# A change to a kernel

A Trainium2 kernel in raw Bass for eight cores. Each change is traced through the code before it is run; then its result is given, and at the end why.

## The inputs

From the reference program:

~~~python
D_MODEL = 1024
BATCH = 8
SEQ = 2048
DEPTH = 2
DEC_BATCH = 8
DEC_SEQ = 64
PAST_LEN = 2048
CHUNK = 64
EPS = 1e-6
N_BRANCH = 3
POOL_WINDOWS = (2, 4, 8, 16)
POOL_GROUPS = 4
POOL_GW = D_MODEL // 8
D_A = POOL_GROUPS * POOL_GW
POOL_HIST = 16 - 1
SGU_LEN = 128
SGU_GROUPS = 4
D_B = D_MODEL // 2
SGU_GW = D_B // SGU_GROUPS
GLA_HEADS = 4
GLA_DK = D_MODEL // 2 // GLA_HEADS
GLA_DV = D_MODEL // GLA_HEADS
D_CK = GLA_HEADS * GLA_DK
D_CV = GLA_HEADS * GLA_DV
GLA_RANK = 16
GLA_NORMALIZER = 16.0
GLA_BLOCK = CHUNK // 4
SPLIT_SIZES = (D_A, D_A, D_B, D_B, D_B, D_CK, D_CK, D_CV, D_CV, GLA_RANK, N_BRANCH * D_MODEL)
D_IN = 2 * D_A + 3 * D_B + 2 * D_CK + 2 * D_CV + GLA_RANK + N_BRANCH * D_MODEL
def setup_inputs(seed: int = 0) -> dict:
    key = jax.random.key(seed)
    ks = jax.random.split(key, 26)
    nrm = lambda k, shape, s: jax.random.normal(k, shape, jnp.float32) * s
    D = D_MODEL
    return {
        "x_prompt": nrm(ks[0], (BATCH, SEQ, D), 1.0),
        "x_sample": nrm(ks[1], (DEC_BATCH, DEC_SEQ, D), 1.0),
        "state_pool": nrm(ks[2], (DEPTH, DEC_BATCH, POOL_HIST, D_A), 1.0),
        "state_gla": nrm(ks[3], (DEPTH, DEC_BATCH, GLA_HEADS, GLA_DK, GLA_DV), 1.0),
        "c_prompt": nrm(ks[4], (BATCH, D), 1.0),
        "c_sample": nrm(ks[5], (DEC_BATCH, D), 1.0),
        "ada_w": nrm(ks[6], (DEPTH, D, 3 * D), 0.3 * D ** -0.5),
        "ada_b": nrm(ks[7], (DEPTH, 3 * D), 0.1),
        "pre_norm_g": 1.0 + nrm(ks[8], (DEPTH, D), 0.05),
        "post_norm_g": 1.0 + nrm(ks[9], (DEPTH, D), 0.05),
        "w_in": nrm(ks[10], (DEPTH, D, D_IN), D ** -0.5),
        "pool_w": nrm(ks[11], (DEPTH, POOL_GROUPS, POOL_GW, POOL_GW), POOL_GW ** -0.5),
        "pool_scale": 1.0 + nrm(ks[12], (DEPTH, D_A), 0.1),
        "sgu_norm_g": 1.0 + nrm(ks[13], (DEPTH, D_B), 0.05),
        "sgu_w": nrm(ks[14], (DEPTH, SGU_GROUPS, SGU_LEN, SGU_LEN), SGU_LEN ** -0.5),
        "sgu_b": 1.0 + nrm(ks[15], (DEPTH, SGU_GROUPS, SGU_LEN), 0.1),
        "gla_wa2": nrm(ks[16], (DEPTH, GLA_RANK, D_CK), GLA_RANK ** -0.5),
        "gla_ba": nrm(ks[17], (DEPTH, D_CK), 0.1),
        "gla_norm_g": 1.0 + nrm(ks[18], (DEPTH, GLA_DV), 0.05),
        "w_oa": nrm(ks[19], (DEPTH, D_A, D), D_A ** -0.5),
        "w_ob": nrm(ks[20], (DEPTH, D_B, D), D_B ** -0.5),
        "w_oc": nrm(ks[21], (DEPTH, D_CV, D), D_CV ** -0.5),
        "w_out": nrm(ks[22], (DEPTH, D, D), D ** -0.5),
    }
~~~

## The kernel

This version passes the check below. Parts that the changes do not touch are left out, as marked.

~~~python
import numpy as np
from contextlib import ExitStack
import concourse.bass as bass
import concourse.mybir as mybir
from concourse.bass_utils import run_bass_kernel_spmd
F32 = mybir.dt.float32
BF16 = mybir.dt.bfloat16
AF = mybir.ActivationFunctionType
ALU = mybir.AluOpType
D = 1024
TP = 2048
TS = 64
NT = TP + TS
DEPTH = 2
# ... lines 15 to 21 left out
NTILE = 17
TILES = [(t * 128, 128) for t in range(16)] + [(TP, TS)]
BLOCKS = [(0, 512, (0, 1, 2, 3)), (512, 512, (4, 5, 6, 7)), (1024, 512, (8, 9, 10, 11)),
          (1536, 512, (12, 13, 14, 15)), (TP, TS, (16,))]
HT_O = 0
YC_O = HT_O + 8 * NT * 2
MT_O = YC_O + 16 * NT * 2
CO_O = MT_O + 8 * NT * 2
WA_O = CO_O + 14336
SC_O = WA_O + 51200
EX_O = SC_O + 10240
ARENA_B = EX_O + 8192
def esize(dt):
    return 4 if dt == F32 else 2
class Region:
    def __init__(self, arena, start, end):
        self.arena, self.p, self.end = arena, start, end
    def __call__(self, shape, dt):
        n = 1
        for s in shape[1:]:
            n *= s
        nbytes = (n * esize(dt) + 31) // 32 * 32
        assert self.p + nbytes <= self.end, (self.p, nbytes, self.end)
        v = self.arena[:, self.p // 4:(self.p + nbytes) // 4]
        if dt != F32:
            v = v.bitcast(dt)
        v = v[:, 0:n]
        if len(shape) == 3:
            v = v.rearrange("p (a b) -> p a b", b=shape[2])
        elif len(shape) == 4:
            v = v.rearrange("p (a b c) -> p a b c", b=shape[2], c=shape[3])
        self.p += nbytes
        return v[0:shape[0]] if shape[0] < 128 else v
K8 = 8192
def weight_plan():
# ... lines 57 to 87 stand in the diff
    w(1, "u", 4 * K8, K8, ("M.full.p", 0, 7, 4, 2))
    w(1, "gb", 0 * K8, K8, ("O.full", 0, 16, 1))
# ... lines 90 to 100 left out
def emit_program(table):
# ... lines 102 to 106 left out
    xin = din("xin", [NT, D])
# ... lines 108 to 110 left out
    ada_w = din("ada_w", [DEPTH, D, 3 * D])
    ada_b = din("ada_b", [DEPTH, 3 * D])
    pre_g = din("pre_g", [DEPTH, D])
    post_g = din("post_g", [DEPTH, D])
# ... lines 115 to 136 left out
    with ExitStack() as es:
        arena = es.enter_context(nc.sbuf_tensor("arena", [128, ARENA_B // 4], F32))
        banks = [es.enter_context(nc.psum_tensor(f"bank{i}", [128, 512], F32)) for i in range(8)]
# ... lines 140 to 145 left out
        def ev(name, *key):
            s = sem(name)
            count[name] += 1
            table[key] = (name, count[name])
            return s, 1
        def evd(name, *key):
            s = sem(name)
            count[name] += 16
            table[key] = (name, count[name])
            return s, 16
        def at(*key):
            name, n = table.get(key, ("first_pass", 0))
            return sem(name), n
        def pbf(b):
            return banks[b][:, :].bitcast(BF16)
        def resident(o, k):
            return Region(arena, o, ARENA_B)([128, k, NT], BF16)
        hT, ycat, mT = resident(HT_O, 8), resident(YC_O, 16), resident(MT_O, 8)
        rc = Region(arena, CO_O, WA_O)
        ident_f = rc([128, 128], F32)
        ident_b = rc([128, 128], BF16)
        masku = rc([128, 128], F32)
# ... lines 168 to 173 stand in the diff
        sgug_bc = rc([128, 512], F32)
        glag_bc = rc([128, 256], F32)
# ... lines 176 to 178 left out
        e16 = rc([128, 1], F32)
        modcs = [rc([128, 24, 2], F32) for _ in range(2)]
# ... lines 181 to 200 stand in the diff
        tA = [r([128, 512], F32) for _ in range(2)]
# ... lines 202 to 221 left out
        vb = [r([128, 1024], BF16) for _ in range(2)]
# ... lines 223 to 230 left out
        Sb = r([128, 4, 256], BF16)
# ... lines 232 to 238 stand in the diff
        gsg = [r([128, 512], F32) for _ in range(3)]
# ... lines 240 to 246 left out
        xnb1 = [r([128, 1024], BF16) for _ in range(2)]
        tmod1 = r([128, 8, 128], F32)
        junk1 = r([128, 1024], BF16)
        r = Region(arena, SC_O, EX_O)
# ... lines 251 to 264 stand in the diff
                W[l, name] = f[:, 0:4096].rearrange("p (k n) -> p k n", n=256)
# ... lines 266 to 272 left out
        def fill(pe, of, key, until):
            b = ring[of][turn[of] % len(ring[of])]
            turn[of] += 1
            if b in emptied:
                pe.wait_ge(*at(*emptied[b]))
            emptied[b] = until
            bank_of[key] = b
            return b
        def bank(*key):
            return bank_of[key]
        def mm8(pe, out, lhs, rhs, n=8):
            for k in range(n):
                ins = pe.matmul(out, lhsT=lhs(k), rhs=rhs(k), start=(k == 0), stop=(k == n - 1))
            return ins
        def steps(n, order):
            for step in range(n + max(order)):
                for s in order:
# ... lines 290 to 296 stand in the diff
            bi, h = divmod(u, 4)
            return (bi, h) + BLOCKS[bi]
# ... lines 299 to 305 stand in the diff
            pe.wait_ge(*at("k.ident"))
            pe.wait_ge(*at("crow.silu"))
            b = fill(pe, "main", ("crow",), ("scT",))
            for k in range(8):
# ... lines 310 to 339 stand in the diff
            pe.wait_ge(*at("P0.xn", l, t))
            b = fill(pe, "main", ("tp", l, t), ("P0.md1", l, t))
            pv = pbf(b).rearrange("p (k t) -> p k t", t=128)
            for k in range(8):
                ins = pe.transpose(out=pv[:, k, 0:R], in_=xn[0:R, k * 128:(k + 1) * 128], identity=ident_b[0:R, 0:R])
            ins.then_inc(*ev("pe_P0", "P0.full", l, t))
        def pe_A(pe, l):
            wa, wg = W[l, "a"], W[l, "ga"]
            for _, s, it in steps(20, (2, 0)):
# ... lines 349 to 353 left out
                if s == 0:
# ... lines 355 to 368 left out
                    if it == 0:
                        pe.wait_ge(*at("w", l, "ga"))
# ... lines 371 to 376 stand in the diff
            bi, g = AORD[it // 4], it % 4
            c0, Wd, tl = BLOCKS[bi]
# ... lines 379 to 391 left out
        def pe_B(pe, l):
            wv, wu, wg = W[l, "vb"], W[l, "u"], W[l, "gb"]
            pe.wait_ge(*at("w", l, "vb"))
            for t in range(NTILE):
                c0, R = TILES[t]
                b = fill(pe, "main", ("B.v", l, t), ("B.vn", l, t) if t < 16 else ("B.vs", l))
                mm8(pe, banks[b][0:R, :], lambda k: hT[:, k, c0:c0 + R], lambda k: wv[:, k, :]).then_inc(
# ... lines 399 to 404 stand in the diff
            for it in range(20):
                bi, g = divmod(it, 4)
                c0, Wd, tl = BLOCKS[bi]
# ... lines 408 to 431 left out
        def pe_C(pe, l):
# ... lines 433 to 437 left out
            for s in range(-6, NTILE + 1):
# ... lines 439 to 501 left out
                if 0 <= s - 1 < NTILE:
# ... lines 503 to 506 left out
                    for c in range(8):
                        ins = pe.transpose(out=o[:, c, 0:R], in_=ycb[(s - 1) % 2][0:R, c * 128:(c + 1) * 128],
                                           identity=ident_b[0:R, 0:R])
                    ins.then_inc(*ev("pe_C", "C.full.y", l, s - 1))
            turn["main"] = turn["six"] % 6
            for it in range(20):
# ... lines 513 to 519 stand in the diff
            for dm in range(8):
                dp, dd = divmod(dm, 2)
# ... lines 522 to 525 left out
                for bi, (c0, Wd, tl) in enumerate(BLOCKS):
# ... lines 527 to 530 left out
                    if dm == 0:
                        pe.wait_ge(*at("G.y", l, 1, 4 * bi + 3))
                    for i in range(3):
                        b = fill(pe, "main", ("M.p", l, dm, bi, i), ("M.mul", l, dm, bi, i))
# ... lines 535 to 540 stand in the diff
            for _, s, t in steps(NTILE, OSTG if l == 0 else OSTG[5:]):
# ... lines 542 to 554 left out
                elif s == 2:
                    pe.wait_ge(*at("M.out", l, 7, min(t // 4, 4)))
                    for hf in range(2):
                        b = fill(pe, "main", ("O", l, t, hf), ("O.t", l, t, hf))
                        mm8(pe, banks[b][0:R, :], lambda k: mT[:, k, c0:c0 + R],
# ... lines 560 to 570 stand in the diff
                pe_C(pe, l)
                pe_M(pe, l)
                pe_O(pe, l)
# ... lines 574 to 587 stand in the diff
                           accum_out=P0[l][3][t % 4][0:R, 0:1]).then_inc(*ev("act_P0", "P0.sq", l, t))
        def act_nrm(act, l, t):
            c0, R = TILES[t]
            xa = xt[t % 8] if l == 0 else xo[t % NXO]
            sa = P0[l][3][t % 4]
            act.wait_ge(*at("P0.ms", l, t))
            act.activation(out=sa[0:R, 2:3], in_=sa[0:R, 1:2], func=AF.Ln, bias=epsc[0:R, :]).then_inc(
                *ev("act_P0", "P0.ln", l, t))
            act.wait_ge(*at("P0.ln", l, t))
            act.activation(out=sa[0:R, 2:3], in_=sa[0:R, 2:3], func=AF.Exp, scale=-0.5).then_inc(
                *ev("act_P0", "P0.rstd", l, t))
            act.wait_ge(*at("P0.rstd", l, t))
            if t >= 2:
                act.wait_ge(*at("P0.full", l, t - 2))
# ... lines 602 to 610 stand in the diff
                    continue
                bi, g = AORD[it // 4], it % 4
                c0, Wd, tl = BLOCKS[bi]
                if s == 0:
# ... lines 615 to 620 left out
                    act.activation(out=ab[:, 16:16 + Wd], in_=banks[bank("A.a", l, it)][:, 0:Wd],
                                   func=AF.Copy).then_inc(*ev("act_A", "A.copied", l, it))
                    act.wait_ge(*at("A.full.g", l, it))
                    if it >= 4:
# ... lines 625 to 630 stand in the diff
                        act.wait_ge(*at("A.pool", l, 4))
                    act.activation(out=orow[0:15, :], in_=banks[bank("A.o", l, bi)][0:15, :], func=AF.Copy).then_inc(
# ... lines 633 to 760 left out
        def act_O(act, l):
            act.wait_ge(*at("M.out", l, 7, 4))
            for _, s, t in steps(NTILE, OSTG if l == 0 else OSTG[5:]):
# ... lines 764 to 785 left out
                elif s == 2:
                    if t >= 5:
                        act.wait_ge(*at("O.t", l, t - 5, 1))
                    for hf in range(2):
# ... lines 790 to 792 left out
                        elif t > 0:
                            act.wait_ge(*at("O.sq", l, t - 1, 1))
                        act.activation(out=junko[0:R, :], in_=banks[bank("O", l, t, hf)][0:R, :], func=AF.Square,
# ... lines 796 to 806 stand in the diff
                act_C(act, l)
                act_M(act, l)
                act_O(act, l)
        def dve_setup(dve):
            dve.memset(ones_f, 1.0).then_inc(*ev("dve_setup", "ones"))
            dve.memset(epsc, EPS).then_inc(*ev("dve_setup", "ones"))
            dve.memset(onec, 1.0).then_inc(*ev("dve_setup", "ones"))
# ... lines 814 to 847 stand in the diff
            dve.wait_ge(*at("P0.sq", l, t))
            dve.tensor_scalar(out=sa[0:R, 1:2], in0=sa[0:R, 0:1], scalar1=1.0 / D, scalar2=None, op0=ALU.mult,
                              op1=ALU.bypass).then_inc(*ev("dve_P0", "P0.ms", l, t))
        def dve_md(dve, l, t):
            c0, R = TILES[t]
            sq = 0 if t < 16 else 1
            modc, tmod = modcs[l], P0[l][1]
            pv = pbf(bank("tp", l, t)).rearrange("p (k t) -> p k t", t=128)
            if t == 0:
                dve.wait_ge(*at("modc", l, 0))
            dve.wait_ge(*at("P0.full", l, t))
            if t >= 1:
                dve.wait_ge(*at("P0.hT", l, t - 1))
            dve.tensor_tensor(out=tmod[:, :, 0:R], in0=pv[:, :, 0:R],
                              in1=modc[:, 8:16, sq:sq + 1].broadcast_to([128, 8, R]), op=ALU.mult).then_inc(
                *ev("dve_P0", "P0.md1", l, t))
            dve.wait_ge(*at("P0.md1", l, t))
            dve.tensor_tensor(out=hT[:, :, c0:c0 + R], in0=tmod[:, :, 0:R],
                              in1=modc[:, 0:8, sq:sq + 1].broadcast_to([128, 8, R]), op=ALU.add).then_inc(
# ... lines 867 to 874 stand in the diff
                dve.wait_ge(*at("P0.full", 1, 16))
# ... lines 876 to 881 left out
            for _, s, it in steps(20, (2, 0)):
                if s is None:
                    continue
# ... lines 885 to 890 stand in the diff
                            dve.wait_ge(*at("A.full.h", l))
# ... lines 892 to 918 left out
                    if bi == 0:
                        dve.tensor_tensor(out=fx[:, 0:15], in0=src[:, 0:15], in1=invc[:, g * 16:g * 16 + 15],
                                          op=ALU.mult).then_inc(*ev("dve_A", "A.fx", l, it))
                        dve.wait_ge(*at("A.fx", l, it))
# ... lines 923 to 928 stand in the diff
                                             scalar=pscale[:, g:g + 1], in1=sga[it % 4][:, 0:Wd], op0=ALU.mult,
                                             op1=ALU.mult).then_inc(*ev("dve_A", "A.y", l, it))
        def dve_B(dve, l):
            dve.wait_ge(*at("small", l))
            for step, s, t in steps(NTILE, (1, 0)):
# ... lines 934 to 938 left out
                if s == 0:
# ... lines 940 to 942 left out
                    dve.bn_stats(out=st[0:R, 0:6], in_=pv[0:R, :]).then_inc(*ev("dve_B", "B.bn", l, t))
# ... lines 944 to 949 stand in the diff
                    if t == 16:
# ... lines 951 to 985 left out
            dve.tensor_tensor(out=yv, in0=yv, in1=banks[bank("G", l, hf, it)][:, 0:Wd], op=ALU.mult).then_inc(
                *ev("dve_G", "G.y", l, hf, it))
        def dve_C(dve, l):
# ... lines 989 to 1062 left out
                            *ev("dve_C", "C.yc", l, t, h))
            for it in range(20):
# ... lines 1065 to 1076 stand in the diff
                    for i in range(3):
# ... lines 1078 to 1085 left out
                        if i == 1:
                            dve.wait_ge(*at("M.mul", l, dm, bi, 1))
                            dve.tensor_tensor(out=tM[0][:, 0:Wd], in0=tM[0][:, 0:Wd], in1=tM[1][:, 0:Wd],
                                              op=ALU.add).then_inc(*ev("dve_M", "M.acc", l, dm, bi))
                    dve.wait_ge(*at("M.mul", l, dm, bi, 2))
# ... lines 1091 to 1096 stand in the diff
                if s is None:
# ... lines 1098 to 1102 left out
                elif s == 7:
                    dve_ms(dve, 1, t)
# ... lines 1105 to 1110 stand in the diff
                                *ev("dve_O", "O.idg", l, t))
                        dve.wait_ge(*at("O.G", l, t, 1))
# ... lines 1113 to 1120 left out
                elif s == 3:
# ... lines 1122 to 1125 left out
                    dve.tensor_scalar(out=sa[0:R, 3:4], in0=sa[0:R, 2:3], scalar1=1.0 / D, scalar2=None, op0=ALU.mult,
# ... lines 1127 to 1139 stand in the diff
                dve_C(dve, l)
# ... lines 1141 to 1177 left out
        def pool_C(pool, l):
            pool.wait_ge(*at("B.sgu", l))
            for s in range(-4, NTILE):
# ... lines 1181 to 1189 left out
                if 0 <= t < 15:
                    pool.wait_ge(*at("C.el", l, 4 * (t // 4) + 3))
                    for h in range(4):
                        pool.wait_ge(*at("C.T", l, t, h))
                        pool.tensor_scalar(out=Sb[:, h, :], in0=Tf[:, h, :], scalar1=elast[:, t, h:h + 1], scalar2=None,
                                           op0=ALU.mult).then_inc(*ev("pool_C", "C.S", l, t))
# ... lines 1196 to 1204 stand in the diff
                        *ev("pool_A", "A.carry", l, bi, g))
                    pool.tensor_copy(out=abuf[g][:, 0:16], in_=abuf[g][:, 512:528]).then_inc(
                        *ev("pool_A", "A.tail", l, bi, g))
        def pool_program(pool):
# ... lines 1209 to 1215 left out
            def load_to(l, name):
                while True:
                    e = WP[todo[0]]
                    load_weight(pool, e)
# ... lines 1220 to 1230 stand in the diff
                if l + 1 < DEPTH:
# ... lines 1232 to 1243 left out
        def sp_small(sp, l):
# ... lines 1245 to 1260 left out
            sp.dma_start(out=glag_bc, in_=gla_g[l].partition_broadcast(128)).then_inc(*evd("small", "small", l))
            if l == 0:
# ... lines 1263 to 1285 stand in the diff
                for bi in (4, 3):
# ... lines 1287 to 1294 left out
                sp.dma_start(out=o_gla[l, 0].rearrange("h d v -> d h v"), in_=Tf).then_inc(*evd("o_gla", "C.gla", l, 15))
                sp.wait_ge(*at("C.fin", l, 16))
# ... lines 1297 to 1303 stand in the diff
                for t in range(NTILE + lag):
# ... lines 1305 to 1345 left out
    table = {}
# ... lines 1347 to 1398 left out
~~~

## The check

Each version is built for the chip and then run in the instruction-level simulator with its race detector on. The run must end, and the outputs must be finite and agree with the reference within bounds. A version can fail by a data race, a semaphore race, a deadlock, NaN or inf, wrong values, a read of memory that it has not written, or a refusal by the build. The simulator fills memory that was never written with NaN and refuses most reads of bytes that still belong to an earlier tile.

## Change 1, to the kernel above

~~~diff
--- before.py
+++ after.py
@@ -57,31 +57,31 @@
     plan = []
     def w(l, name, off, size, *after):
         plan.append((l, name, off, size, after))
-    for c in range(6):
-        w(0, ("ada", c), c * K8, K8)
-    w(0, "a", 0 * K8, K8, ("ada.full", 0, 0))
-    w(0, "ga", 1 * K8, K8, ("ada.full", 0, 1))
-    w(0, "vb", 2 * K8, K8, ("ada.full", 0, 2))
-    w(0, "u", 3 * K8, K8, ("ada.full", 0, 3))
-    w(0, "gb", 4 * K8, K8, ("ada.full", 0, 4))
+    w(0, "a", 0 * K8, K8, ("adaw", 4))
+    w(0, "ga", 1 * K8, K8)
+    w(0, "vb", 2 * K8, K8)
+    w(0, "u", 3 * K8, K8)
+    w(0, "gb", 4 * K8, K8)
     w(0, "zl", 6 * K8, 2048, ("zeros",))
-    w(0, "q", 5 * K8, K8, ("ada.full", 0, 5))
+    w(0, "q", 5 * K8, K8)
     w(0, "k", 0 * K8, K8, ("A.full.a", 0, 19))
     w(0, "vc", 1 * K8, 2 * K8, ("A.full.g", 0, 19), ("B.full.v", 0, 16))
     w(0, ("gc", 0), 3 * K8, K8, ("B.full.u", 0, 19))
     w(0, ("gc", 1), 4 * K8, K8, ("B.full.g", 0, 19))
-    w(1, ("ada", 0), 5 * K8, K8, ("C.full.q", 0, 19))
-    w(1, ("ada", 1), 0 * K8, K8, ("C.full.k", 0, 19))
-    w(1, ("ada", 2), 1 * K8, K8, ("C.full.v", 0, 16, 1))
-    w(1, ("ada", 3), 2 * K8, K8, ("C.full.v", 0, 16, 1))
-    w(1, ("ada", 4), 5 * K8, K8, ("ada.full", 1, 0))
-    w(1, ("ada", 5), 0 * K8, K8, ("ada.full", 1, 1))
-    w(0, ("m", 0), 0, 20480, ("ada.full", 1, 5), ("ada.full", 1, 2), ("ada.full", 1, 3))
-    w(0, ("m", 1), 20480, 20480, ("ada.full", 1, 3), ("G.full", 0, 0, 19), ("G.full", 0, 1, 19))
+    w(0, ("m", 0), 0, 20480, ("C.full.k", 0, 19), ("C.full.v", 0, 16, 1))
+    w(0, ("m", 1), 20480, 20480, ("C.full.v", 0, 16, 1), ("G.full", 0, 0, 19), ("G.full", 0, 1, 19))
+    w(0, ("ada", 4), -1, K8, ("C.full.y", 0, 16), ("C.sq", 0, 16, 3))
+    w(0, ("ada", 5), -1, K8, ("adac.full", 0))
     w(0, ("m", 2), 0, 20480, ("M.full.p", 0, 1, 4, 2))
-    w(1, "a", 5 * K8, K8, ("ada.full", 1, 4))
+    w(1, ("ada", 0), -1, K8, ("adac.full", 1))
+    w(1, ("ada", 1), -1, K8, ("adac.full", 2))
+    w(1, "a", 5 * K8, K8, ("C.full.q", 0, 19))
     w(0, ("m", 3), 20480, 20480, ("M.full.p", 0, 3, 4, 2))
+    w(1, ("ada", 2), -1, K8, ("adac.full", 3))
+    w(1, ("ada", 3), -1, K8, ("adac.full", 4))
     w(0, "wout", 0, 2 * K8, ("M.full.p", 0, 5, 4, 2))
+    w(1, ("ada", 4), -1, K8, ("adac.full", 5))
+    w(1, ("ada", 5), -1, K8, ("adac.full", 6))
     w(1, "zl", 6 * K8, 2048, ("C.full.z", 0, 4))
     w(1, "ga", 2 * K8, K8, ("M.full.p", 0, 7, 4, 2))
     w(1, "vb", 3 * K8, K8, ("M.full.p", 0, 7, 4, 2))
@@ -168,6 +168,9 @@
         invc = rc([128, 64], F32)
         ones_f = rc([128, 128], F32)
         scT = rc([128, 8, 2], BF16)
+        scTf = rc([128, 8, 2], F32)
+        adcs = [rc([128, 40], F32) for _ in range(2)]
+        smask = rc([128, 512], BF16)
         pool_wb = rc([128, 4, 128], BF16)
         WT = rc([128, 4, 128], BF16)
         pscale = rc([128, 4], F32)
@@ -181,20 +184,18 @@
         epsc = rc([128, 1], F32)
         onec = rc([128, 1], F32)
         crow = Region(arena, SC_O, EX_O)([2, 1024], F32)
-        stgs, mods, preg2s, postg2s = [], [], [], []
-        for l in range(DEPTH):
-            r = Region(arena, YC_O if l == 0 else MT_O, CO_O)
-            mods.append(r([2, 3072], F32))
-            preg2s.append(r([2, 1024], F32))
-            postg2s.append(r([2, 1024], F32))
-            r = Region(arena, SC_O + 4096, EX_O) if l == 0 else Region(arena, MT_O + 24576, CO_O)
-            stgs.append(r([128, 4, 128], F32))
-        r = Region(arena, YC_O + 24576, CO_O)
+        stgs = [Region(arena, SC_O + 4096, EX_O)([128, 4, 128], F32), Region(arena, MT_O + 24576, CO_O)([128, 4, 128], F32)]
+        r = Region(arena, YC_O, MT_O)
+        modr = r([2, 2048], F32)
+        adr = [r([40, 128], F32) for _ in range(2)]
+        r = Region(arena, YC_O + 4 * NT * 2, MT_O)
         xt = [r([128, 1024], F32) for _ in range(8)]
-        xnb0 = [r([128, 1024], BF16) for _ in range(2)]
-        tmod0 = r([128, 8, 128], F32)
+        xnb0 = [r([128, 1024], BF16) for _ in range(4)]
         junk0 = r([128, 1024], BF16)
-        st00 = [r([128, 4], F32) for _ in range(4)]
+        ssx = r([128, 17], F32)
+        rsx = r([128, 17], F32)
+        r = Region(arena, MT_O, CO_O)
+        adach = [r([128, 2048], F32) for _ in range(4)]
         r = Region(arena, MT_O, CO_O)
         abuf = [r([128, 528], F32) for _ in range(4)]
         abS = [r([128, 80], F32) for _ in range(4)]
@@ -232,7 +233,6 @@
         ktok = [r([128, 512], BF16) for _ in range(2)]
         attm = [r([128, 4, 128], BF16) for _ in range(2)]
         r = Region(arena, EX_O, ARENA_B)
-        smask = r([128, 512], BF16)
         ycb = [r([128, 1024], BF16) for _ in range(2)]
         junkc = [r([128, 256], BF16) for _ in range(2)]
         r = Region(arena, SC_O, EX_O)
@@ -251,14 +251,15 @@
         stO = [r([128, 8], F32) for _ in range(5)]
         junko = r([128, 512], BF16)
         st01 = [r([128, 4], F32) for _ in range(4)]
-        P0 = [(xnb0, tmod0, junk0, st00), (xnb1, tmod1, junk1, st01)]
+        P0 = [None, (xnb1, tmod1, junk1, st01)]
         WP = weight_plan()
         def wflat(off, size):
             o = WA_O + off
             return arena[:, o // 4:(o + size) // 4].bitcast(BF16)
+        ada_slot = Region(arena, EX_O, ARENA_B)([128, 4096], BF16)
         W, WG = {}, {}
         for l, name, off, size, _ in WP:
-            f = wflat(off, size)
+            f = wflat(off, size) if off >= 0 else ada_slot
             if name == "zl":
                 W[l, name] = f.rearrange("p (k n) -> p k n", n=128)
             elif isinstance(name, tuple) and name[0] == "m":
@@ -290,7 +291,9 @@
                     if 0 <= step - s < n:
                         yield step, s, step - s
                 yield step, None, None
-        P0_L0 = (6, 5, 4, 3, 2, 0)
+        XSEQ = (0, 1, 2, 3, 4, 5, 6, 7, 8, 9, 10, 11, 16, 12, 13, 14, 15)
+        XLATE = (8, 9, 10, 11, 16, 12, 13, 14, 15)
+        ADAC = ((0, 4), (0, 5), (1, 0), (1, 1), (1, 2), (1, 3), (1, 4), (1, 5))
         OSTG = (10, 9, 8, 7, 6, 5, 4, 3, 2, 0)
         NU = 20
         def unit(u):
@@ -299,7 +302,7 @@
         def of_tile(buf, t):
             bi, j = divmod(t, 4)
             return buf[bi % 2][:, :, j * 128:j * 128 + TILES[t][1]]
-        AORD = (0, 4, 1, 2, 3)
+        AORD = (0, 1, 2, 4, 3)
         def hist(l, t):
             return 0 if t < 16 else 1
         def pe_setup(pe):
@@ -310,30 +313,62 @@
                 ins = pe.transpose(out=banks[b][:, 2 * k:2 * k + 2], in_=crow[0:2, k * 128:(k + 1) * 128],
                                    identity=ident_f[0:2, 0:2])
             ins.then_inc(*ev("pe_setup", "crow.full"))
+            pe.wait_ge(*at("adr"))
+            b = fill(pe, "main", ("adr",), ("adc",))
+            for l in range(DEPTH):
+                ins = pe.transpose(out=banks[b][:, l * 64:l * 64 + 40], in_=adr[l], identity=ident_f[0:40, 0:40])
+            ins.then_inc(*ev("pe_setup", "adr.full"))
         def pe_small(pe, l):
             pe.wait_ge(*at("stg", l))
             b = fill(pe, "main", ("WT", l), ("WT", l))
             for g in range(4):
                 ins = pe.transpose(out=banks[b][:, g * 128:(g + 1) * 128], in_=stgs[l][:, g, :], identity=ident_f)
             ins.then_inc(*ev("pe_setup", "WT.full", l))
-        def pe_ada(pe, l):
+        def pe_x0(pe, t):
+            c0, R = TILES[t]
+            pe.wait_ge(*at("P0.xn", 0, t))
+            b = fill(pe, "main", ("tp", 0, t), ("P0.raw", 0, t))
+            pv = pbf(b).rearrange("p (k t) -> p k t", t=128)
+            for k in range(8):
+                ins = pe.transpose(out=pv[:, k, 0:R], in_=xnb0[xslot(t)][0:R, k * 128:(k + 1) * 128],
+                                   identity=ident_b[0:R, 0:R])
+            ins.then_inc(*ev("pe_P0", "P0.full", 0, t))
+        def pe_head(pe):
+            pe.wait_ge(*at("identb"))
             pe.wait_ge(*at("scT"))
-            for cg in range(6):
-                pe.wait_ge(*at("w", l, ("ada", cg)))
-                b = fill(pe, "main", ("ada", l, cg), ("ada.add", l, cg))
-                wv = W[l, ("ada", cg)]
-                mm8(pe, banks[b][0:2, :], lambda k: scT[:, k, :], lambda k: wv[:, k, :]).then_inc(
-                    *ev("pe_ada", "ada.full", l, cg))
-                if cg == 3:
-                    pe_cols(pe, l, 0, 16, ("ada.pre", l))
-            pe_cols(pe, l, 16, 24, ("ada.post", l))
-        def pe_cols(pe, l, j0, j1, ready):
-            pe.wait_ge(*at(*ready))
-            b = fill(pe, "main", ("cols", l, j0), ("modc", l, j0))
-            for j in range(j0, j1):
-                ins = pe.transpose(out=banks[b][:, 2 * j:2 * j + 2], in_=mods[l][0:2, j * 128:(j + 1) * 128],
+            for t in range(4):
+                pe_x0(pe, t)
+            ab = [fill(pe, "main", ("ada", 0, cg), ("ada.row", cg)) for cg in range(4)]
+            for c in range(8):
+                pe.wait_ge(*at("adaw", c))
+                for cg in range(4):
+                    ins = pe.matmul(banks[ab[cg]][0:2, :], lhsT=scTf[:, c, :], rhs=adach[c % 4][:, cg * 512:(cg + 1) * 512],
+                                    start=(c == 0), stop=(c == 7))
+                    if c == 7:
+                        ins.then_inc(*ev("pe_ada", "ada.full", 0, cg))
+                if c < 7:
+                    ins.then_inc(*ev("pe_ada", "ada.mm", c))
+                if c < 4:
+                    pe_x0(pe, 4 + c)
+            pe.wait_ge(*at("ada.row", 1))
+            pe.wait_ge(*at("ada.row", 3))
+            b = fill(pe, "main", ("cols",), ("modc", 0, 0))
+            for j in range(16):
+                ins = pe.transpose(out=banks[b][:, 2 * j:2 * j + 2], in_=modr[0:2, j * 128:(j + 1) * 128],
                                    identity=ident_f[0:2, 0:2])
-            ins.then_inc(*ev("pe_ada", "cols.full", l, j0))
+            ins.then_inc(*ev("pe_ada", "cols.full"))
+        def pe_late(pe, it):
+            for t in {5: (8, 9, 10, 11), 8: (16, 12, 13, 14), 9: (15,)}.get(it, ()):
+                pe_x0(pe, t)
+        def pe_adac(pe, i):
+            l, cg = ADAC[i]
+            pe.wait_ge(*at("w", l, ("ada", cg)))
+            wv = W[l, ("ada", cg)]
+            b = fill(pe, "main", ("adac", i), ("adac.add", i))
+            for j in range(4):
+                ins = mm8(pe, banks[b][:, 2 * j:2 * j + 2], lambda k: wv[:, k, j * 128:(j + 1) * 128],
+                          lambda k: scT[:, k, :])
+            ins.then_inc(*ev("pe_ada", "adac.full", i))
         def pe_tp(pe, l, t):
             c0, R = TILES[t]
             xn = P0[l][0][t % 2]
@@ -371,6 +406,8 @@
                     b = fill(pe, "main", ("A.g", l, it), ("A.silu", l, it))
                     mm8(pe, banks[b][:, 0:Wd], lambda k: wg[:, k, gs], lambda k: hT[:, k, c0:c0 + Wd]).then_inc(
                         *ev("pe_A", "A.full.g", l, it))
+                    if l == 0:
+                        pe_late(pe, it)
                 elif it < 18:
                     pe_A_y(pe, l, it)
         def pe_A_y(pe, l, it):
@@ -399,6 +436,8 @@
                     *ev("pe_B", "B.full.v", l, t))
                 if t in (0, 1):
                     pe_A_y(pe, l, 18 + t)
+                if t == 2 and l == 0:
+                    pe_small(pe, 0)
             pe.wait_ge(*at("WT", l))
             pe.wait_ge(*at("w", l, "u"))
             pe.wait_ge(*at("w", l, "gb"))
@@ -513,7 +552,6 @@
                 pe_gc(pe, l, 0, it)
             if l + 1 < DEPTH:
                 pe_small(pe, l + 1)
-                pe_ada(pe, l + 1)
             for it in range(20):
                 pe_gc(pe, l, 1, it)
         def pe_M(pe, l):
@@ -535,6 +573,8 @@
                         mm8(pe, banks[b][:, 0:Wd], lambda k: wo[:, KOFF[i] + k, ds],
                             lambda k: ycat[:, KOFF[i] + k, c0:c0 + Wd], KN[i]).then_inc(
                             *ev("pe_M", "M.full.p", l, dm, bi, i))
+                if l == 0:
+                    pe_adac(pe, dm)
         def pe_O(pe, l):
             wo = W[l, "wout"]
             pe.wait_ge(*at("w", l, "wout"))
@@ -560,11 +600,7 @@
                             lambda k: wo[:, k, hf * 512:(hf + 1) * 512]).then_inc(*ev("pe_O", "O.full", l, t, hf))
         def pe_program(pe):
             pe_setup(pe)
-            pe_small(pe, 0)
-            pe_ada(pe, 0)
-            for _, s, t in steps(NTILE, P0_L0):
-                if s == 5:
-                    pe_tp(pe, 0, t)
+            pe_head(pe)
             for l in range(DEPTH):
                 pe_A(pe, l)
                 pe_B(pe, l)
@@ -574,14 +610,56 @@
         def act_setup(act):
             act.wait_ge(*at("crow"))
             act.activation(out=crow, in_=crow, func=AF.Silu).then_inc(*ev("act_setup", "crow.silu"))
+            act.wait_ge(*at("ones"))
+        def act_x0_sq(act, t):
+            R = TILES[t][1]
+            act.wait_ge(*at("x", 0, t))
+            if XSEQ.index(t) >= 1:
+                act.wait_ge(*at("P0.sq", 0, XSEQ[XSEQ.index(t) - 1]))
+            act.activation(out=junk0[0:R, :], in_=xt[XSEQ.index(t) % 8][0:R, :], func=AF.Square,
+                           accum_out=ssx[0:R, t:t + 1]).then_inc(*ev("act_P0", "P0.sq", 0, t))
+        def act_x0_rstd(act, t0, t1, R):
+            act.wait_ge(*at("P0.sq", 0, max(range(t0, t1), key=XSEQ.index)))
+            act.activation(out=rsx[0:R, t0:t1], in_=ssx[0:R, t0:t1], func=AF.Ln, bias=epsc[0:R, :], scale=1.0 / D).then_inc(
+                *ev("act_P0", "P0.ln", 0, t0))
+            act.wait_ge(*at("P0.ln", 0, t0))
+            act.activation(out=rsx[0:R, t0:t1], in_=rsx[0:R, t0:t1], func=AF.Exp, scale=-0.5).then_inc(
+                *ev("act_P0", "P0.rstd", 0, t0))
+            for t in range(t0, t1):
+                table[("P0.rstd", 0, t)] = table[("P0.rstd", 0, t0)]
+        def act_x0_raw(act, t):
+            c0, R = TILES[t]
+            act.wait_ge(*at("P0.full", 0, t))
+            act.activation(out=hT[:, :, c0:c0 + R], in_=pbf(bank("tp", 0, t)).rearrange("p (k t) -> p k t", t=128)[:, :, 0:R],
+                           func=AF.Copy).then_inc(*ev("act_P0", "P0.raw", 0, t))
+        def act_head(act):
+            for _, s, t in steps(8, (3, 1, 0)):
+                if s == 0:
+                    act_x0_sq(act, t)
+                elif s == 1:
+                    act_x0_rstd(act, t, t + 1, 128)
+                elif s == 3:
+                    act_x0_raw(act, t)
+            for cg in (0, 1):
+                act.wait_ge(*at("ada.full", 0, cg))
+                act.activation(out=modr[:, cg * 512:(cg + 1) * 512], in_=banks[bank("ada", 0, cg)][0:2, :],
+                               func=AF.Copy).then_inc(*ev("act_ada", "ada.row", cg))
+        def act_late(act, it):
+            for t in {3: (8, 9), 4: (10, 11), 6: (16, 12), 7: (13, 14, 15)}.get(it, ()):
+                act_x0_sq(act, t)
+            if it == 4:
+                act_x0_rstd(act, 8, 12, 128)
+            if it == 7:
+                act_x0_rstd(act, 12, 16, 128)
+                act_x0_rstd(act, 16, 17, TS)
+            for t in {5: (8, 9, 10, 11), 9: (16, 12, 13, 14), 10: (15,)}.get(it, ()):
+                act_x0_raw(act, t)
         def act_sq(act, l, t):
             c0, R = TILES[t]
             xa = xt[t % 8] if l == 0 else xo[t % NXO]
             act.wait_ge(*(at("x", 0, t) if l == 0 else at("O.add", 0, t)))
             if t >= 4:
                 act.wait_ge(*at("P0.xn", l, t - 4))
-            if l == 0 and t == 0:
-                act.wait_ge(*at("modc", 0, 16))
             if t >= 1:
                 act.wait_ge(*at("P0.sq", l, t - 1))
             act.activation(out=P0[l][2][0:R, :], in_=xa[0:R, :], func=AF.Square,
@@ -602,9 +680,7 @@
             act.activation(out=P0[l][0][t % 2][0:R, :], in_=xa[0:R, :], func=AF.Copy,
                            scale=sa[0:R, 2:3]).then_inc(*ev("act_P0", "P0.xn", l, t))
         def act_A(act, l):
-            if l == 0:
-                act.wait_ge(*at("P0.hT", 0, 16))
-            else:
+            if l == 1:
                 act.wait_ge(*at("O.full", 0, 16, 1))
             for _, s, it in steps(20, (2, 0)):
                 if s is None:
@@ -625,6 +701,8 @@
                         act.wait_ge(*at("A.y", l, it - 4))
                     act.activation(out=sga[it % 4][:, 0:Wd], in_=banks[bank("A.g", l, it)][:, 0:Wd],
                                    func=AF.Silu).then_inc(*ev("act_A", "A.silu", l, it))
+                    if l == 0:
+                        act_late(act, it)
                 elif bi in (3, 4) and g == 3:
                     act.wait_ge(*at("A.full.o", l, bi))
                     if bi == 3:
@@ -796,11 +874,7 @@
                                        accum_out=sa[0:R, hf:hf + 1]).then_inc(*ev("act_O", "O.sq", l, t, hf))
         def act_program(act):
             act_setup(act)
-            for _, s, t in steps(NTILE, P0_L0):
-                if s == 4:
-                    act_nrm(act, 0, t)
-                elif s == 2:
-                    act_sq(act, 0, t)
+            act_head(act)
             for l in range(DEPTH):
                 act_A(act, l)
                 act_B(act, l)
@@ -814,34 +888,78 @@
             dve.wait_ge(*at("crow.full"))
             dve.tensor_copy(out=scT, in_=banks[bank("crow")][:, 0:16].rearrange("p (k s) -> p k s", s=2)).then_inc(
                 *ev("dve_setup", "scT"))
+            dve.tensor_copy(out=scTf, in_=banks[bank("crow")][:, 0:16].rearrange("p (k s) -> p k s", s=2)).then_inc(
+                *ev("dve_setup", "scT"))
+            dve.wait_ge(*at("adr.full"))
+            for l in range(DEPTH):
+                dve.tensor_copy(out=adcs[l], in_=banks[bank("adr")][:, l * 64:l * 64 + 40]).then_inc(*ev("dve_setup", "adc"))
+        def xslot(t):
+            return XSEQ.index(t) % 4
+        def dve_x0_xn(dve, t):
+            R = TILES[t][1]
+            n = XSEQ.index(t)
+            dve.wait_ge(*at("P0.rstd", 0, t))
+            if n >= 4:
+                dve.wait_ge(*at("P0.full", 0, XSEQ[n - 4]))
+            dve.tensor_scalar(out=xnb0[n % 4][0:R, :], in0=xt[n % 8][0:R, :], scalar1=rsx[0:R, t:t + 1], scalar2=None,
+                              op0=ALU.mult, op1=ALU.bypass).then_inc(*ev("dve_P0", "P0.xn", 0, t))
+        def dve_x0_mod(dve, bi):
+            c0, Wd, tl = BLOCKS[bi]
+            sq = 1 if bi == 4 else 0
+            for t in tl:
+                dve.wait_ge(*at("P0.raw", 0, t))
+            for k in range(8):
+                dve.tensor_scalar(out=hT[:, k, c0:c0 + Wd], in0=hT[:, k, c0:c0 + Wd], scalar1=modcs[0][:, 8 + k, sq:sq + 1],
+                                  scalar2=modcs[0][:, k, sq:sq + 1], op0=ALU.mult, op1=ALU.add).then_inc(
+                    *ev("dve_P0", "P0.hT", 0, tl[-1]))
+        def dve_head(dve):
+            for t in range(8):
+                dve_x0_xn(dve, t)
+            for cg in (2, 3):
+                dve.wait_ge(*at("ada.full", 0, cg))
+                dve.tensor_copy(out=modr[:, cg * 512:(cg + 1) * 512], in_=banks[bank("ada", 0, cg)][0:2, :]).then_inc(
+                    *ev("dve_ada", "ada.row", cg))
+            dve.wait_ge(*at("cols.full"))
+            dve.wait_ge(*at("adc"))
+            mc, ad = modcs[0], adcs[0]
+            dve.tensor_tensor(out=mc[:, 0:16, :], in0=banks[bank("cols")][:, 0:32].rearrange("p (j s) -> p j s", s=2),
+                              in1=ad[:, 0:16].unsqueeze(2).broadcast_to([128, 16, 2]), op=ALU.add).then_inc(
+                *ev("dve_ada", "modc.add"))
+            dve.wait_ge(*at("modc.add"))
+            dve.scalar_tensor_tensor(out=mc[:, 8:16, :], in0=mc[:, 8:16, :], scalar=1.0,
+                                     in1=ad[:, 24:32].unsqueeze(2).broadcast_to([128, 8, 2]), op0=ALU.add,
+                                     op1=ALU.mult).then_inc(*ev("dve_ada", "modc", 0, 0))
+            dve.wait_ge(*at("modc", 0, 0))
+            dve_x0_mod(dve, 0)
+            dve_x0_mod(dve, 1)
+        def dve_late(dve, it):
+            for t in {5: (8, 9, 10, 11), 8: (16, 12, 13, 14), 9: (15,)}.get(it, ()):
+                dve_x0_xn(dve, t)
+            for bi in {7: (2,), 10: (4,), 11: (3,)}.get(it, ()):
+                dve_x0_mod(dve, bi)
+        def dve_adac(dve, i):
+            l, cg = ADAC[i]
+            j0 = cg * 4
+            mc, ad = modcs[l], adcs[l]
+            dve.wait_ge(*at("adac.full", i))
+            dve.tensor_tensor(out=mc[:, j0:j0 + 4, :], in0=banks[bank("adac", i)][:, 0:8].rearrange("p (j s) -> p j s", s=2),
+                              in1=ad[:, j0:j0 + 4].unsqueeze(2).broadcast_to([128, 4, 2]), op=ALU.add).then_inc(
+                *ev("dve_ada", "adac.add", i))
+            dve.wait_ge(*at("adac.add", i))
+            if 2 <= cg < 4:
+                dve.scalar_tensor_tensor(out=mc[:, j0:j0 + 4, :], in0=mc[:, j0:j0 + 4, :], scalar=1.0,
+                                         in1=ad[:, 16 + j0:20 + j0].unsqueeze(2).broadcast_to([128, 4, 2]), op0=ALU.add,
+                                         op1=ALU.mult).then_inc(*ev("dve_ada", "modc", l, 0))
+            elif cg >= 4:
+                dve.tensor_tensor(out=mc[:, j0:j0 + 4, :], in0=mc[:, j0:j0 + 4, :],
+                                  in1=ad[:, 16 + j0:20 + j0].unsqueeze(2).broadcast_to([128, 4, 2]), op=ALU.mult).then_inc(
+                    *ev("dve_ada", "modc", l, 16))
         def dve_small(dve, l):
             dve.wait_ge(*at("k.ident"))
             dve.wait_ge(*at("WT.full", l))
             dve.tensor_tensor(out=WT, in0=banks[bank("WT", l)][:, :].rearrange("p (g i) -> p g i", i=128),
                               in1=masku.unsqueeze(1).broadcast_to([128, 4, 128]), op=ALU.mult).then_inc(
                 *ev("dve_setup", "WT", l))
-        def dve_ada(dve, l):
-            mod = mods[l]
-            dve.wait_ge(*at("adarows", l))
-            for cg in range(6):
-                cs = slice(cg * 512, (cg + 1) * 512)
-                dve.wait_ge(*at("ada.full", l, cg))
-                dve.tensor_tensor(out=mod[:, cs], in0=banks[bank("ada", l, cg)][0:2, :], in1=mod[:, cs],
-                                  op=ALU.add).then_inc(*ev("dve_ada", "ada.add", l, cg))
-                if cg == 3:
-                    dve.wait_ge(*at("ada.add", l, 3))
-                    dve.scalar_tensor_tensor(out=mod[:, 1024:2048], in0=mod[:, 1024:2048], scalar=1.0, in1=preg2s[l],
-                                             op0=ALU.add, op1=ALU.mult).then_inc(*ev("dve_ada", "ada.pre", l))
-                    dve_cols(dve, l, 0, 16)
-            dve.wait_ge(*at("ada.add", l, 5))
-            dve.tensor_tensor(out=mod[:, 2048:3072], in0=mod[:, 2048:3072], in1=postg2s[l], op=ALU.mult).then_inc(
-                *ev("dve_ada", "ada.post", l))
-            dve_cols(dve, l, 16, 24)
-        def dve_cols(dve, l, j0, j1):
-            dve.wait_ge(*at("cols.full", l, j0))
-            dve.tensor_copy(out=modcs[l][:, j0:j1, :],
-                            in_=banks[bank("cols", l, j0)][:, 2 * j0:2 * j1].rearrange("p (j s) -> p j s", s=2)).then_inc(
-                *ev("dve_ada", "modc", l, j0))
         def dve_ms(dve, l, t):
             R = TILES[t][1]
             sa = P0[l][3][t % 4]
@@ -867,8 +985,6 @@
                 *ev("dve_P0", "P0.hT", l, t))
         def dve_A(dve, l):
             if l == 0:
-                dve.wait_ge(*at("P0.hT", 0, 16))
-                dve.wait_ge(*at("small", l))
                 dve.wait_ge(*at("k.ident"))
             else:
                 dve.wait_ge(*at("O.full", 0, 16, 1))
@@ -885,6 +1001,8 @@
                 bi, g = AORD[it // 4], it % 4
                 c0, Wd, tl = BLOCKS[bi]
                 if s == 0:
+                    if l == 0:
+                        dve_late(dve, it)
                     ab, w = (abuf if bi < 4 else abS)[g], POOL_W[g]
                     if bi == 4:
                         if g == 0:
@@ -923,6 +1041,8 @@
                         dve.tensor_tensor(out=d[:, 0:15], in0=fx[:, 0:15], in1=ab[:, 16:31], op=ALU.subtract).then_inc(
                             *ev("dve_A", "A.d", l, it))
                 else:
+                    if it == 0:
+                        dve.wait_ge(*at("small", l))
                     dve.wait_ge(*at("A.full.y", l, it))
                     dve.wait_ge(*at("A.silu", l, it))
                     dve.scalar_tensor_tensor(out=ycat[:, g, c0:c0 + Wd], in0=banks[bank("A.y", l, it)][:, 0:Wd],
@@ -944,6 +1064,8 @@
                     dve.wait_ge(*at("B.bn", l, t))
                     dve.bn_aggr(out=st[0:R, 6:8], in_=st[0:R, 0:6]).then_inc(*ev("dve_B", "B.var", l, t))
                 else:
+                    if t == 3 and l == 0:
+                        dve_small(dve, 0)
                     dve.wait_ge(*at("B.rstd", l, t))
                     dve.scalar_tensor_tensor(out=st[0:R, 9:10], in0=st[0:R, 6:7], scalar=-1.0, in1=st[0:R, 8:9],
                                              op0=ALU.mult, op1=ALU.mult).then_inc(*ev("dve_B", "B.nmr", l, t))
@@ -1065,12 +1187,9 @@
                 dve_gc(dve, l, 0, it)
             if l + 1 < DEPTH:
                 dve_small(dve, l + 1)
-                dve_ada(dve, l + 1)
             for it in range(20):
                 dve_gc(dve, l, 1, it)
         def dve_M(dve, l):
-            if l + 1 < DEPTH:
-                dve.wait_ge(*at("cols.full", l + 1, 16))
             dve.wait_ge(*at("C.gla", l, 16))
             for dm in range(8):
                 for bi, (c0, Wd, tl) in enumerate(BLOCKS):
@@ -1091,6 +1210,8 @@
                     dve.tensor_tensor(out=mT[:, dm, c0:c0 + Wd], in0=tM[0][:, 0:Wd], in1=tM[1][:, 0:Wd],
                                       op=ALU.add).then_inc(*ev("dve_M", "M.out", l, dm, bi))
                     dve.wait_ge(*at("M.out", l, dm, bi))
+                if l == 0:
+                    dve_adac(dve, dm)
         def dve_O(dve, l):
             dve.wait_ge(*at("M.full.p", l, 7, 4, 2))
             for _, s, t in steps(NTILE, OSTG if l == 0 else OSTG[5:]):
@@ -1105,6 +1226,7 @@
                 elif s == 4:
                     if t in (0, 16):
                         sq = 0 if t < 16 else 1
+                        dve.wait_ge(*at("modc", l, 16))
                         for k in range(8):
                             dve.tensor_scalar(out=idg[:, k, :], in0=ident_f, scalar1=modcs[l][:, 16 + k, sq:sq + 1],
                                               scalar2=None, op0=ALU.mult, op1=ALU.bypass).then_inc(
@@ -1127,13 +1249,7 @@
                                       op1=ALU.bypass).then_inc(*ev("dve_O", "O.ms", l, t))
         def dve_program(dve):
             dve_setup(dve)
-            dve_small(dve, 0)
-            dve_ada(dve, 0)
-            for _, s, t in steps(NTILE, P0_L0):
-                if s == 6:
-                    dve_md(dve, 0, t)
-                elif s == 3:
-                    dve_ms(dve, 0, t)
+            dve_head(dve)
             for l in range(DEPTH):
                 dve_A(dve, l)
                 dve_B(dve, l)
@@ -1196,9 +1312,13 @@
                 if t == 15:
                     pool.wait_ge(*at("C.S0", l))
                     pool.tensor_copy(out=Sb2, in_=T2).then_inc(*ev("pool_C", "C.S", l, 15))
-        def pool_A(pool, l):
+        def pool_A(pool, l, load_to):
             for it in range(20):
                 bi, g = AORD[it // 4], it % 4
+                if l == 0 and it == 1:
+                    load_to(0, "vb")
+                if l == 0 and it == 8:
+                    load_to(0, "q")
                 if bi < 3:
                     pool.wait_ge(*at("A.d", l, it))
                     pool.tensor_copy(out=carry[:, g:g + 1], in_=tA[it % 2][:, 511:512]).then_inc(
@@ -1220,11 +1340,10 @@
                     todo[0] += 1
                     if e[0:2] == (l, name):
                         break
-            load_to(0, ("ada", 5))
+            load_to(0, "ga")
             pool_small(pool, 0)
-            load_to(0, "q")
             for l in range(DEPTH):
-                pool_A(pool, l)
+                pool_A(pool, l, load_to)
                 load_to(l, "k")
                 load_to(l, ("gc", 1))
                 pool_C(pool, l)
@@ -1263,23 +1382,34 @@
                 sp.wait_ge(*at("zeros"))
             sp.dma_start(out=wa2a[0:16, :], in_=gla_wa2[l]).then_inc(*evd("wa2", "wa2", l))
             sp.dma_start(out=wa2a[16:17, :], in_=gla_ba[l].rearrange("(o n) -> o n", o=1)).then_inc(*evd("wa2", "wa2", l))
-        def sp_adarows(sp, l):
-            sp.dma_start(out=mods[l], in_=ada_b[l].partition_broadcast(2)).then_inc(*evd("adarows", "adarows", l))
-            sp.dma_start(out=preg2s[l], in_=pre_g[l].partition_broadcast(2)).then_inc(*evd("adarows", "adarows", l))
-            sp.dma_start(out=postg2s[l], in_=post_g[l].partition_broadcast(2)).then_inc(*evd("adarows", "adarows", l))
+        def sp_adarows(sp):
+            for l in range(DEPTH):
+                for r0, src, n in ((0, ada_b, 24), (24, pre_g, 8), (32, post_g, 8)):
+                    sp.dma_start(out=adr[l][r0:r0 + n, :], in_=src[l].rearrange("(j p) -> j p", p=128)).then_inc(
+                        *evd("adr", "adr"))
+        def sp_x0(sp, t):
+            c0, R = TILES[t]
+            n = XSEQ.index(t)
+            if n >= 8:
+                sp.wait_ge(*at("P0.xn", 0, XSEQ[n - 8]))
+            sp.dma_start(out=xt[n % 8][0:R, :], in_=xin[c0:c0 + R, :]).then_inc(*evd("x%d" % (n % 8), "x", 0, t))
         def sp_program(sp):
             sp.dma_start(out=crow, in_=c2).then_inc(*evd("crow", "crow"))
             for dst, src in ((ident_f, k_ident), (masku, k_masku), (invc, k_invc), (e16, k_e16)):
                 sp.dma_start(out=dst, in_=src).then_inc(*evd("consts", "k.ident"))
+            sp_adarows(sp)
+            for t in range(8):
+                sp_x0(sp, t)
+            for c in range(8):
+                if c >= 4:
+                    sp.wait_ge(*at("ada.mm", c - 4))
+                sp.dma_start(out=adach[c % 4], in_=ada_w[0][c * 128:(c + 1) * 128, 0:2048]).then_inc(
+                    *evd("adaw%d" % (c % 4), "adaw", c))
+            for t in XLATE[0:4]:
+                sp_x0(sp, t)
             sp_small(sp, 0)
-            sp_adarows(sp, 0)
-            for t in range(NTILE):
-                c0, R = TILES[t]
-                if t == 0:
-                    sp.wait_ge(*at("w", 0, ("ada", 3)))
-                if t >= 8:
-                    sp.wait_ge(*at("P0.xn", 0, t - 8))
-                sp.dma_start(out=xt[t % 8][0:R, :], in_=xin[c0:c0 + R, :]).then_inc(*evd("x%d" % (t % 8), "x", 0, t))
+            for t in XLATE[4:]:
+                sp_x0(sp, t)
             for l in range(DEPTH):
                 sp.wait_ge(*at("A.full.g", l, 0))
                 sp.dma_start(out=hrow[0:15, :], in_=spool[l]).then_inc(*evd("hrow", "A.hrow", l))
@@ -1297,7 +1427,6 @@
                 sp.dma_start(out=o_gla[l, 1].rearrange("h d v -> d h v"), in_=T2).then_inc(*evd("o_gla", "C.gla", l, 16))
                 if l + 1 < DEPTH:
                     sp_small(sp, l + 1)
-                    sp_adarows(sp, l + 1)
                 src, dst = (xin, x1s) if l == 0 else (x1s, y)
                 sp.wait_ge(*at("M.full.p", l, 7, 4, 2))
                 lag = 5
~~~

### Trace

1. The diff, hunk by hunk.
   - `weight_plan`: layer-0 ada slices leave WA. Eight ada slices go to offset -1, and the `after` keys change.
   - CO: `scTf`, `adcs` and `smask` are added.
   - YC and MT: `modr`, `adr`, `xt`, `xnb0` (4 slots), `ssx`, `rsx` and `adach` (4 slots).
   - EX: `smask` leaves and `ada_slot` enters.
   - `AORD` becomes (0,1,2,4,3); `XSEQ` and `ADAC` are new.
   - PE: `adr` transposes, `pe_head`, `pe_late`, `pe_adac`, and a later `pe_small(0)`.
   - ACT and DVE: head, late and adac parts; old waits on `P0.hT` 0,16 are dropped.
   - Pool: loads move inside `pool_A`.
   - SP: new order for x, ada and small.

2. Space. `modr` is 8192 B and `adr` 2×512, so 9216 B, below 4·2112·2 = 16896 where `xt` begins. From there: 32768 + 8192 + 2048 + 96 + 96 ends at 60096, below 67584. `adach` is 4×8192 = 32768, below 33792. `ada_slot` is 8192, exactly EX. CO's visible entries sum to 9120 B of 14336; lines 176 to 178 are left out, so the total cannot be formed.

3. Do `modr` and `adr` meet `ycat[:, 0..3]`, which covers the same 16896 bytes? DVE writes `ycat[:, g, ...]` only in `dve_A`, after `dve.wait_ge(*at("cols.full"))` and `dve.wait_ge(*at("adr.full"))`. The PE has read both by then. `xt` starts exactly past k = 3, so late x tiles coexist with the A outputs.

4. `adach` against `abuf`, both at MT_O. ACT first writes `abuf` after the A matmul of it 0. That matmul follows the last ada matmul on the PE, and the Trainium skill's TensorE page states that matmuls start and complete in program order. DVE's own MT writes follow `cols.full`. Slot reuse by DMA is held by `sp.wait_ge(*at("ada.mm", c - 4))`, carried by the last of four matmuls of the chunk.

5. Head banks. Lines 266 to 272, the rings, are left out; with eight "main" banks the fills are crow 0, adr 1, tp0-3 2-5, ada 6,7,0,1, tp4-7 2-5, cols 6. Bank 0 waits for `scT`, whose key now records the second of two copies. Banks 2-5 wait for `P0.raw` 0..3, which ACT reaches at steps 3 to 6. Four ada groups stay open in separate banks, so no `first_mm` clears another group's bits. Cols reuses bank 6 after `ada.row` 0. A smaller ring could not hold this, but the printed lines do not show one.

6. Head order. ACT at step n does raw(n-3), rstd(n-1), sq(n). DVE xn(t) needs rstd(t); PE x0(t) needs xn(t). PE takes tiles 4..7 after chunks 0..3, which need only x0 of 0..3 and DMAs. Pool's "a" waits `adaw` 4, which needs `ada.mm` 0, with no Pool load in between. `identb` is recorded in no printed line, and lines 1209 to 1215 are left out; PE's wait names it, so nothing is claimed against it.

7. Is `epsc` ready for ACT's Ln? `act.wait_ge(*at("ones"))` holds for the last of the three memsets. Ln takes scale 1/D and bias eps, Exp takes -0.5. For groups, `max(range(t0, t1), key=XSEQ.index)` gives 11 and 15, and tile 16 is done alone on 64 rows, so no unwritten row of `ssx` is read.

8. Late tiles. x8 is n = 8, slot 0, and waits xn 0. x16 is n = 12, slot 4, and waits xn 4. x15 is n = 16, slot 0, and waits xn 8. ACT squares 15 at it 7; xn 8 comes from DVE at it 5, needing rstd 8 from ACT at it 4. No cycle there. xn16 (n = 12) waits `P0.full` 8 from PE it 5; xn15 at it 9 waits `P0.full` 16 from PE it 8.

9. Could late transposes block the ring? At it 5 the eight preceding fills are a3, g3, y2, a4, g4, y3, a5, g5. Tiles 8..11 take a3, g3, y2 and a4, all emptied without tile 8. At it 8 four tiles are filled; at step 10 y8 takes tile 16's bank, emptied by ACT raw at it 9, after `A.full.g` 9, already issued. No engine waits for a later step of its own.

10. Modulation. Block 2 is done by DVE at it 7, before PE it 8. Block 4 is done at it 10 for it 12, block 3 at it 11 for it 16. `dve_x0_mod` waits every raw of its block and records `P0.hT` under `tl[-1]`. The PE wait in lines 355 to 368 is left out. The vectors agree: columns 0:8 shift, 8:16 become (1 + scale)·pre_g from `ad` 24:32.

11. `AORD`. Block 4 uses `abS`, so it does not disturb `abuf` between blocks 2 and 3. Output order remains 4 then 3, matching `for bi in (4, 3)` and ACT's `A.pool` wait. The history transpose and the `tA` reuse waits are in left-out lines.

12. `stgs[0]` at SC_O+4096 is now written during A and read in B at t = 2. `crow` ends at 4096. Whether A or B scratch lies there is in lines 202 to 221. DVE's `dve_small(0)` runs at step 4, after PE issued the transpose; PE then waits `WT` before using it. No cycle.

13. WA and `ada_slot`. m0 (0..20480) covers k and part of vc, both waited. m1 covers the rest of vc and both gc. "a" at 40960 replaces q and waits `C.full.q`. The first ada slice waits `C.full.y` 16 and `C.sq`, so `ycb` and `junkc` are finished; each later slice waits the preceding `adac.full`.

14. Cycle in M? `pe_adac(1)` needs ada (0,5), after adac 0. Slice (1,0) follows m2, which waits dm 1. Slice (1,2) follows m3, which waits dm 3 and is used at adac 4. Slice (1,4) follows wout, which waits dm 5 and is used at adac 6. All are met before their use. Pool lines 1232 to 1243 are left out.

15. Adac values. Gate: j0 = 16 or 20, `ad` 32:40 is post_g, read by `idg` after the new `modc` l,16 wait. For layer 1 the scale slices record `modc` 1,0, which `dve_md` waits for; the shift slices precede them on the same counter. Four start flags in one bank are harmless, as each group of eight has closed and only bits are cleared.

16. Removed waits. ACT's and DVE's `P0.hT` 16 waits are dropped; `small` moved before the first `pscale` read; the `cols.full` wait in `dve_M` guarded `mods`, which no longer exists, while `stgs[1]` is covered by `WT.full`.

17. No fault follows from the printed lines. The riskiest new access is the DMA into reused `xt` slots during A, closed by `sp.wait_ge(*at("P0.xn", 0, XSEQ[n - 8]))`. What remains open is the unseen placement of scratch beside `stgs[0]`. The version should pass.

Verdict before the run: it passes the check (chance of passing: 66 in 100).

### Result

The version passed the check. It also gave the right result on a Trainium2 chip.

## Why change 1 passed

A near version deadlocked:

~~~text
DeadlockException: Deadlock detected!
simulate(): machine quiescent with 5 timeline(s) still parked — deadlock:
  Core 0: PL waits for SP, SP waits for DVE, DVE waits for PL.
  Core 0: PL is stuck at I-18397 (EventSemaphore, just before kernel.py:1287): x0 (Sem159) is 32 and must be >= 48. SP I-19114 (DMACopy, kernel.py:1392) would add 16, but comes 1 instruction after I-19113, where SP is stuck.
  Core 0: SP is stuck at I-19113 (EventSemaphore, just before kernel.py:1392): dve_P0 (Sem106) is 24 and must be >= 25. DVE I-14540 (TensorScalarPtr, kernel.py:904) would add 1, but comes 33 instructions after I-14507, where DVE is stuck; 83 more instructions would add to it.
[cut]
~~~

From that version to this one:

~~~diff
--- before.py
+++ after.py
@@ -60,6 +60,6 @@
     w(0, "a", 0 * K8, K8, ("adaw", 4))
     w(0, "ga", 1 * K8, K8)
-    w(0, "vb", 2 * K8, K8, ("x", 0, 11))
-    w(0, "u", 3 * K8, K8, ("x", 0, 15))
+    w(0, "vb", 2 * K8, K8)
+    w(0, "u", 3 * K8, K8)
     w(0, "gb", 4 * K8, K8)
     w(0, "zl", 6 * K8, 2048, ("zeros",))
@@ -1313,7 +1313,11 @@
                     pool.wait_ge(*at("C.S0", l))
                     pool.tensor_copy(out=Sb2, in_=T2).then_inc(*ev("pool_C", "C.S", l, 15))
-        def pool_A(pool, l):
+        def pool_A(pool, l, load_to):
             for it in range(20):
                 bi, g = AORD[it // 4], it % 4
+                if l == 0 and it == 1:
+                    load_to(0, "vb")
+                if l == 0 and it == 8:
+                    load_to(0, "q")
                 if bi < 3:
                     pool.wait_ge(*at("A.d", l, it))
@@ -1339,7 +1343,6 @@
             load_to(0, "ga")
             pool_small(pool, 0)
-            load_to(0, "q")
             for l in range(DEPTH):
-                pool_A(pool, l)
+                pool_A(pool, l, load_to)
                 load_to(l, "k")
                 load_to(l, ("gc", 1))
~~~

The place most likely to break is Pool's order: weight loads and `pool_A` share one queue. In the near version Pool ran `load_to(0, "q")` before `pool_A`, and `u` carried `("x", 0, 15)`. Tiles 0, 8 and 15 use x slot 0, so that key is x0 = 48; the message finds x0 at 32.

Tile 15's load is held by `sp.wait_ge(*at("P0.xn", 0, XSEQ[n - 8]))` with n = 16, that is xn of tile 8. `dve_head` makes 8 + 8 + 8 = 24 increments of dve_P0, so tile 8 is the 25th, as in the message. DVE makes it in `dve_late` at it 5. The message says DVE waits for Pool; the pair is cut, but it is likely a `pool_A` result such as `A.carry`, which Pool had not begun to produce.

Now `u` has no x key, and the loads stand inside `pool_A` at it 1 and it 8, so Pool waits for no late x tile and serves the early iterations of `pool_A` before `q`. No run with either edit alone is shown. The rule comes from the code and the message: a queue must not wait for a result that depends on work behind that wait.

The trace in hindsight. The forecast was right. Steps 8 and 9 come nearest to the fault, tracing the late x tiles and the transposes between SP, ACT, DVE and PE; step 8 has the edge from tile 15's load to tile 8's xn. Step 12 is loose in saying that `stgs[0]` is written during A, since SP issues `sp_small(sp, 0)` after waits on `ada.mm` 3 and xn 0 to 3 only, so nothing holds that write until A.

The Pool side was only named in step 1 ("loads move inside `pool_A`") and touched in steps 6, 13 and 14; no step ran `load_to(0, "vb")` or `load_to(0, "q")` against `pool_A`, where the near version locked.

Steps 5 and 9 assumed eight main banks, and steps 2, 6, 10, 11, 12 and 14 met left-out lines. The pass answers for this build the doubts over `identb`, PE's block waits, scratch beside `stgs[0]` and CO space.

To carry over. When DMA loads with waits are placed on a queue that also does compute, follow each wait to its producer and check that the producer needs nothing which stands later on that same queue.
